# A change to a kernel

A Trainium2 kernel in Tile for eight cores. Each change is traced through the code before it is run; then its result is given, and at the end why.

## The inputs

From the reference program:

~~~python
D_MODEL = 1024
BATCH = 1
SEQ = 256
DEPTH = 2
EPS = 1e-6
GM_WIDTH = 512
GM_GROUPS = 4
GM_GROUP_DIM = GM_WIDTH // GM_GROUPS
GM_CHUNK = 128
SSM_INNER = 1024
SSM_HEAD_DIM = 64
SSM_HEADS = SSM_INNER // SSM_HEAD_DIM
SSM_GROUPS = 2
SSM_STATE = 128
SSM_CONV = 4
SSM_CONV_DIM = SSM_INNER + 2 * SSM_GROUPS * SSM_STATE
SSM_CHUNK = 128
DA_HEADS = 4
DA_HEAD_DIM = 64
DA_V_DIM = 2 * DA_HEAD_DIM
DA_QK_WIDTH = DA_HEADS * 2 * DA_HEAD_DIM
DA_WIDTH = DA_HEADS * DA_V_DIM
ROPE_DIM = DA_HEAD_DIM // 4
ROPE_THETA = 500000.0
Q_BLOCK = 128
N_BRANCH = 3
IN_SIZES = (GM_WIDTH, GM_WIDTH, SSM_INNER, SSM_CONV_DIM, SSM_HEADS, DA_QK_WIDTH, DA_QK_WIDTH, DA_WIDTH, N_BRANCH * D_MODEL)
IN_DIM = sum(IN_SIZES)
FFN_DIM = 2816
FFN_CONV = 3
kernel_name = 'hybrid_gmlp_ssd_diffattn_block'
~~~

The reference program's inputs, by name, type and shape, before any split over the cores:

~~~text
x: bfloat16 [1, 256, 1024]
attn_norm_g: bfloat16 [2, 1024]
w_in: bfloat16 [2, 1024, 8208]
gm_v_norm_g: bfloat16 [2, 512]
gm_w_s: bfloat16 [2, 4, 128, 128]
gm_b_s: bfloat16 [2, 4, 128]
ssm_conv_w: bfloat16 [2, 1536, 4]
ssm_conv_b: bfloat16 [2, 1536]
ssm_dt_bias: bfloat16 [2, 16]
ssm_a_log: bfloat16 [2, 16]
ssm_d: bfloat16 [2, 16]
ssm_norm_g: bfloat16 [2, 1024]
da_q_norm_g: bfloat16 [2, 64]
da_k_norm_g: bfloat16 [2, 64]
da_lambda: bfloat16 [2, 4, 64]
da_subln_g: bfloat16 [2, 128]
w_branch_a: bfloat16 [2, 512, 1024]
w_branch_b: bfloat16 [2, 1024, 1024]
w_branch_c: bfloat16 [2, 512, 1024]
w_out: bfloat16 [2, 1024, 1024]
ffn_norm_g: bfloat16 [2, 1024]
ffn_w_up: bfloat16 [2, 1024, 5632]
ffn_conv_w: bfloat16 [2, 5632, 3]
ffn_conv_b: bfloat16 [2, 5632]
ffn_w_down: bfloat16 [2, 2816, 1024]
~~~

## The kernel

This version passes the check below. Parts that the changes do not touch are left out, as marked.

~~~python
import contextlib
import math
import numpy as np
import ml_dtypes
import concourse.bass as bass
from concourse import mybir
AF = mybir.ActivationFunctionType
ALU = mybir.AluOpType
BF = mybir.dt.bfloat16
F32 = mybir.dt.float32
EPS = 1e-6
L = 2
GROUPS = [list(range(8))]
GC = 0.7978845608028654
def input_shard_spec():
    return {}
def _consts():
    U = np.triu(np.ones((128, 128), np.float32))
    ident = np.eye(128, dtype=np.float32)
    pos = np.arange(256, dtype=np.float32)
    inv = (1.0 / (500000.0 ** (np.arange(0, 16, 2, dtype=np.float32) / 16))).astype(np.float32)
    ang = pos[:, None] * inv[None, :]
    cos, sin = np.cos(ang).astype(np.float32), np.sin(ang).astype(np.float32)
    tab = np.concatenate([cos, cos, -sin, sin], axis=1).reshape(2, 128, 32).transpose(1, 0, 2).reshape(128, 64)
    negL = (U - 1.0) * 1e30
# ... lines 26 to 29 left out
    hi = bf(tab)
    return np.concatenate([hi, bf(tab - hi.astype(np.float32)), bf(ident), bf(U), bf(negL)], axis=1), bf(mask.reshape(256, 256)), tab
def kernel(tc, ins, outs):
    nc = tc.nc
    ins = {k: v[tuple(slice(None) for _ in v.shape)] for k, v in ins.items()}
    V, S, G, T = nc.vector, nc.scalar, nc.gpsimd, nc.tensor
    X = mybir.AxisListType.X
# ... lines 37 to 39 left out
    cf_d = nc.inline_tensor(cf_np, name="cf32")
    pid = nc.sync.partition_id()
    own = nc.tensor.partition_id() % 2
    grp4 = nc.vector.partition_id() // 4 * 4
    with contextlib.ExitStack() as es:
        pool = es.enter_context(tc.sbuf_pool(name="sb", bufs=1))
        wk = es.enter_context(tc.sbuf_pool(name="wk", bufs=1))
        pp = es.enter_context(tc.psum_pool(name="ps", bufs=7))
        pr_ = es.enter_context(tc.psum_pool(name="psr", bufs=1))
        def ps(shape, dt=F32):
            return pp.tile(shape, dt, name="p", tag="p")
        def sb(shape, dt, name, bufs=1):
            return wk.tile(shape, dt, name=name, tag=name, bufs=bufs)
        def P(shape, dt, name, tag=None):
            return pool.tile(shape, dt, name=name, tag=tag) if tag else pool.tile(shape, dt, name=name)
        def bcast(src):
            return src.partition_broadcast(128)
        sd = nc.sync.dma_start
        x_in = ins["x"]
# ... lines 59 to 63 left out
        ident, Ub, negL, ones = (cbt[:, 128 * i:128 * i + 128] for i in range(1, 5))
# ... lines 65 to 74 left out
        prw = P([1, 1164], BF, "prw")
        def row(a, n, src, eng=None):
            (eng or nc.sync).dma_start(out=prw[0:1, a:a + n].rearrange("o (l c) -> o l c", l=L), in_=src.partition_broadcast(1))
        row(0, 128, ins["da_q_norm_g"], nc.gpsimd)
        row(128, 128, ins["da_k_norm_g"], nc.gpsimd)
        nc.gpsimd.dma_start(out=prw[0:1, 640:1152].rearrange("o (l v c) -> o l v c", l=L, v=4), in_=ins["da_lambda"].partition_broadcast(1))
        row(384, 256, ins["da_subln_g"], nc.gpsimd)
        cw = P([128, 2, L, 4], BF, "cw")
        brow = P([1, L, 2, 128], BF, "brow")
        gws = P([128, L, 128], BF, "gws")
        def win_tiles(l):
            return dict(wt=P([128, 8, 578], BF, f"wt{l}"),
                        wx=P([128, 8, 128], BF, f"wx{l}", "wx"), wz=P([128, 8, 128], BF, f"wz{l}", "wz"),
                        wg=P([128, 8, 384], BF, f"wg{l}", "wg"))
        def load_win(l, W, params, what):
            w = ins["w_in"][l].rearrange("(k p) c -> p k c", p=128)
            def d(o, off, n, pieces):
                st = 8 // pieces
                for i in range(pieces):
                    sd(out=o[:, st * i:st * i + st], in_=w[:, st * i:st * i + st, bass.ds(off, n)])
            hd = (pid // 2) * 128
            wt, wx, wg = W["wt"], W["wx"], W["wg"]
            bco = (pid % 4) // 2 * 256 + pid // 4 * 128 + (pid % 2) * 64
            par = []
            if params:
                cbv = ins["ssm_conv_b"]
                par = [
                    lambda: sd(out=tabt[:], in_=cf_d[:, bass.ds((pid % 2) * 32, 32)]),
                    lambda: sd(out=cw[0:64, 1], in_=ins["ssm_conv_w"][:, bass.ds(bco + 1024, 64), :].rearrange("l c k -> c l k")),
                    lambda: sd(out=cw[64:128, 1], in_=ins["ssm_conv_w"][:, bass.ds(bco + 1024, 64), :].rearrange("l c k -> c l k")),
                    lambda: sd(out=brow[:, :, 1, 0:64], in_=cbv[:, bass.ds(bco + 1024, 64)].partition_broadcast(1)),
                    lambda: row(1152, 4, ins["ssm_dt_bias"][:, bass.ds(pid * 2, 2)]),
                    lambda: row(1156, 4, ins["ssm_a_log"][:, bass.ds(pid * 2, 2)]),
                    lambda: sd(out=maskt, in_=mk_d[bass.ds((pid % 2) * 128, 128), :]),
                    lambda: sd(out=cw[:, 0], in_=ins["ssm_conv_w"][:, bass.ds(pid * 128, 128), :].rearrange("l c k -> c l k")),
                    lambda: sd(out=brow[:, :, 0], in_=cbv[:, bass.ds(pid * 128, 128)].partition_broadcast(1)),
                    lambda: row(256, 128, ins["gm_v_norm_g"][:, bass.ds(pid * 64, 64)]),
                    lambda: row(1160, 4, ins["ssm_d"][:, bass.ds(pid * 2, 2)]),
                    lambda: sd(out=rows2[0:2, :], in_=ins["ssm_norm_g"][:, bass.ds(pid * 128, 128)]),
                    lambda: sd(out=rows2[2:4, :], in_=ins["gm_b_s"][:, bass.ds(pid // 2, 1), :].rearrange("l o t -> (l o) t")),
                    lambda: sd(out=gws[:], in_=ins["gm_w_s"][:, bass.ds(pid // 2, 1), :, :].rearrange("l o t s -> t (l o) s")),
                ]
            def p(n=1):
                for _ in range(n):
                    if par:
                        par.pop(0)()
            pieces = dict(
                k=lambda: d(wt[:, :, 0:128], hd + 4112, 128, 1),
                d=lambda: d(wt[:, :, 128:130], pid * 2 + 3584, 2, 1),
                e=lambda: d(wt[:, :, 130:194], bco + 3072, 64, 1),
                q=lambda: d(wt[:, :, 194:322], hd + 3600, 128, 1),
                v=lambda: d(wt[:, :, 322:450], hd + 4624, 128, 1),
                m=lambda: (d(wt[:, :, 450:514], pid * 64 + 512, 64, 1), d(wt[:, :, 514:578], pid * 64, 64, 1)),
                x=lambda: d(wx[:, :, 0:128], pid * 128 + 2048, 128, 1),
                z=lambda: d(W["wz"][:], pid * 128 + 1024, 128, 1),
                a=lambda: d(wg[:, :, 0:128], pid * 128 + 5136, 128, 1),
                b=lambda: d(wg[:, :, 128:256], pid * 128 + 6160, 128, 1),
                c=lambda: d(wg[:, :, 256:384], pid * 128 + 7184, 128, 1),
            )
            for ch in what:
                if ch == ".":
                    p()
                else:
                    pieces[ch]()
            p(len(par))
        def br_tiles(l):
            return (P([128, 8, 128], BF, f"wa{l}"), P([128, 4, 128], BF, f"wc{l}"), P([128, 8, 128], BF, f"wb{l}"), P([128, 1024], BF, f"wo{l}"))
        def load_wa(l):
            cs = bass.ds(pid * 128, 128)
            sd(out=br[l][0][0:64], in_=ins["w_branch_a"][l].rearrange("(k p) c -> p k c", p=64)[:, :, cs])
        def dup_wa(l):
            sd(out=br[l][0][64:128], in_=br[l][0][0:64])
# ... lines 147 to 155 left out
        def load_wo(l):
            cs = bass.ds(pid * 128, 128)
            for i in range(2):
                ks = slice(512 * i, 512 * i + 512)
                sd(out=br[l][3][:, ks], in_=ins["w_out"][l, cs, ks])
        def ffn_tiles(l):
            return P([128, 8, 2, 352], BF, f"wup{l}", "wup"), P([128, 3, 1024], BF, f"wd{l}", "wd")
        def load_up(l, qs, n):
            u = ins["ffn_w_up"][l].rearrange("(k p) c -> p k c", p=128)
            for q in qs:
                for gv in range(2):
                    sd(out=ff[l][0][:, n * q:n * q + n, gv, :], in_=u[:, n * q:n * q + n, bass.ds(pid * 352 + gv * 2816, 352)])
        def load_down(l, js):
            wd, dn = ff[l][1], ins["ffn_w_down"][l]
            for j in js:
                m = 128 if j < 2 else 96
                sd(out=wd[0:m, j, :], in_=dn[bass.ds(pid * 352 + 128 * j, m), :])
        win, br, ff = [None, None], [None, None], [None, None]
        win[0] = win_tiles(0)
        load_win(0, win[0], True, "k.de...q..v.m.x..z.a....c.")
        x32 = P([32, 1024], BF, "x32", "of")
        br[0] = br_tiles(0)
        fcw = P([128, L, 2, 3, 3], BF, "fcw")
        fcb = P([128, L, 2, 3], BF, "fcb")
        fw = ins["ffn_conv_w"].rearrange("l (g c) k -> l g c k", g=2)
        fb = ins["ffn_conv_b"].rearrange("l (g c) -> l g c", g=2)
        def load_fconv(l):
            for gv in range(2):
                sd(out=fcw[:, l, gv, 0:2, :], in_=fw[l, gv, bass.ds(pid * 352, 256), :].rearrange("(j p) k -> p j k", p=128))
                sd(out=fcw[0:96, l, gv, 2, :], in_=fw[l, gv, bass.ds(pid * 352 + 256, 96), :])
                sd(out=fcb[:, l, gv, 0:2], in_=fb[l, gv, bass.ds(pid * 352, 256)].rearrange("(j p) -> p j", p=128))
                sd(out=fcb[0:96, l, gv, 2:3], in_=fb[l, gv, bass.ds(pid * 352 + 256, 96)].unsqueeze(1))
        ff[0] = ffn_tiles(0)
        NS = 16
# ... lines 190 to 207 left out
        bufs = [b] * L
# ... lines 209 to 212 left out
        E = mybir.EngineType
        cc = es.enter_context(tc.collective(replica_groups=GROUPS, shared_outs=shared, sems=NS * L))
        es.enter_context(tc.manual_schedule(engines={E.PE, E.Activation, E.DVE, E.Pool, E.SP}))
        def gather(dst, src, sem, pat="R P F -> S P R F"):
            inc = cc.remote_dma_broadcast_einops(dst, src, remote_sem=sem, repeat=pat)
            return lambda: cc.wait_inc(sem, inc, acquire=[dst])
        def a2a(dst, src, sem):
            inc = cc.remote_dma_broadcast_einops(dst, src, remote_sem=sem, rearrange="R P S F -> S P R F")
            return lambda: cc.wait_inc(sem, inc, acquire=[dst])
# ... lines 222 to 239 left out
        def act_rsqrt(out, in_, n, shape, name):
            t = sb(shape, F32, "rl_" + name)
            S.activation(t[:], in_, AF.Ln, bias=epst[:, 0:1], scale=1.0 / n)
            S.activation(out, t[:], AF.Exp, scale=-0.5)
        def pool_rsqrt(out, ss, eps):
            t = sb([128, 2], F32, "prt", bufs=2)[:, 0:ss.shape[1]]
            G.tensor_scalar(out=t, in0=ss[:], scalar1=eps, scalar2=None, op0=ALU.add)
            G.tensor_tensor(out=out[:], in0=t, in1=mhalf[:, 0:ss.shape[1]], op=ALU.pow)
        def warm(n):
            if n == 0:
                return
            p = ps([128, 512])
            for _ in range(n):
                T.matmul(p[:], lhsT=ident, rhs=cbt[:, 128:640], start=True, stop=True)
# ... lines 254 to 267 left out
        V.scalar_tensor_tensor(out=junk[:, 1, :], in0=xt[:, 1, :], scalar=1.0, in1=xt[:, 1, :], op0=ALU.mult, op1=ALU.mult, accum_out=ss0[:, 1:2])
# ... lines 269 to 276 left out
        V.tensor_scalar(out=pbs[:, 0:128], in0=ppr[:, 0:128], scalar1=0.125, scalar2=None, op0=ALU.mult)
# ... lines 278 to 292 left out
        def setup_rope(l):
            for u in range(3):
                qi = 0 if u == 2 else 1
                A = pbs[:].rearrange("p (q l d) -> p q l d", q=2, l=L)[:, qi, l]
# ... lines 297 to 304 left out
        G.tensor_tensor(out=tabs[:], in0=cbt[:, 0:64], in1=cbt[:, 64:128], op=ALU.add)
# ... lines 306 to 310 left out
        vgh = P([128, L, 64], F32, "vgh")
        gbh = P([128, L], F32, "gbh")
# ... lines 313 to 316 left out
        sgf = P([128, L, 128], F32, "sgf")
        diag = P([128, L, 2, 4, 128], BF, "diag")
        nlam = P([128, L], F32, "nlam")
        gwT = P([128, L, 128], BF, "gwT")
# ... lines 321 to 323 left out
        def setup_conv(i):
            V.tensor_scalar(out=cwf[:, i], in0=cw[:, i], scalar1=0.5, scalar2=None, op0=ALU.mult)
            if i == 0:
                V.tensor_scalar(out=browh[:, :, 0], in0=brow[:, :, 0], scalar1=0.5, scalar2=None, op0=ALU.mult)
            else:
                V.tensor_scalar(out=browh[:, :, 1].rearrange("o l (d c) -> o l d c", d=2), in0=brow[:, :, 1, 0:64].unsqueeze(2).to_broadcast([1, L, 2, 64]), scalar1=0.5, scalar2=None, op0=ALU.mult)
            setup_diag(0, i)
        def setup_diag(l, i):
            for k in range(4):
                V.tensor_scalar(out=diag[:, l, i, k, :], in0=ident, scalar1=cwf[:, i, l, k:k + 1], scalar2=None, op0=ALU.mult)
        def setup_dt():
            p = ps([128, 8])
            T.matmul(p[:], lhsT=onesrow[0:1, 0:128], rhs=prw[0:1, 1152:1160], start=True, stop=True)
            V.tensor_copy(dtbf[:].rearrange("p l h -> p (l h)"), p[:, 0:4])
            S.activation(aneg[:].rearrange("p l h -> p (l h)"), p[:, 4:8], AF.Exp)
# ... lines 339 to 354 left out
        def setup_sgf(q):
            V.tensor_copy(nlam[:], q[:, 0:L])
            for l in range(L):
                V.tensor_scalar(out=sgf[:, l], in0=q[:, L + 128 * l:L + 128 + 128 * l], scalar1=(1.0 - lam_init[l]) * math.sqrt(128.0), scalar2=None, op0=ALU.mult)
        def setup_misc():
            p = ps([128, 128])
            T.matmul(p[:], lhsT=onesrow[0:1, 0:128], rhs=prw[0:1, 256:384], start=True, stop=True)
            V.tensor_scalar(out=vgh[:].rearrange("p l c -> p (l c)"), in0=p[:], scalar1=0.5 * math.sqrt(512.0), scalar2=None, op0=ALU.mult)
        def setup_gw(l):
            pw = ps([128, 128], BF)
            T.transpose(pw[:], gws[:, l, :], ident)
            V.tensor_tensor(out=gwT[:, l, :], in0=pw[:], in1=Ub, op=ALU.mult)
        def sum_norm_send(bufs2, waits, rscale, xc, gcol, B, sems, fill, xname, ld, extra=None):
            x1 = sb([128, 8, 32], F32, xname)
            sq = sb([128, 8, 32], BF, "nsq")
# ... lines 370 to 394 left out
        def hold(eng, bit):
            if eng is S:
                S.copy(bit, onesrow[0:1, 0:1])
            else:
                V.memset(bit, 0.0)
# ... lines 400 to 415 left out
        def layer(l, xc, wait_h, hooks, late, holds, loads):
            sems = cc.sems[NS * l:NS * l + NS]
            B = bufs[l]
            W = win[l]
# ... lines 420 to 436 left out
            vg = sb([128, 2, 256], BF, "vg")
# ... lines 438 to 477 left out
            S.activation(qsq[:, 2, :], pq[:], AF.Square)
            S.copy(qk[:, 2, :], pq[:])
            S.activation(nab[:], nab[:], AF.Ln, bias=1.0)
            for g in (slice(0, 4), slice(4, 6)):
                V.tensor_reduce(out=qss[:, g], in_=qsq6[:, g], axis=X, op=ALU.add)
                G.tensor_tensor(out=qb[:, g, 0:8], in0=qk6[:, g, 8:16], in1=rB[:, g, 0:8], op=ALU.mult)
                G.tensor_tensor(out=qb[:, g, 8:16], in0=qk6[:, g, 0:8], in1=rB[:, g, 8:16], op=ALU.mult)
                V.tensor_tensor(out=qm[:, g], in0=qk6[:, g], in1=rA[:, g], op=ALU.mult)
            if l == 1:
                S.copy(vg[:, 0, :], pv[0][:])
            act_rsqrt(qrs[:], qss[:], 64, [128, 6], "q")
            xb = sb([128, 131], BF, "xbp")
            S.copy(xb[:], pxc[:])
            V.tensor_tensor(out=qm[:, :, 0:16], in0=qm[:, :, 0:16], in1=qb[:], op=ALU.add)
            for g in (slice(0, 4), slice(4, 6)):
                V.tensor_tensor(out=qr6[:, g], in0=qm[:, g], in1=qrs[:, g].unsqueeze(2).to_broadcast([128, g.stop - g.start, 64]), op=ALU.mult)
            S.preload_act_table_set("exp_and_others")
            dt = sb([128, 4], F32, "dt")
            V.scalar_tensor_tensor(out=dt[:], in0=d4, scalar=0.0, in1=nab[:], op0=ALU.max, op1=ALU.add)
            dta = sb([128, 4], F32, "dta")
            V.scalar_tensor_tensor(out=dta[:].rearrange("p (c h) -> p c h", c=2), in0=dt[:].rearrange("p (c h) -> p c h", c=2), scalar=-1.0, in1=aneg[:, l, :].unsqueeze(1).to_broadcast([128, 2, 2]), op0=ALU.mult, op1=ALU.mult)
            dhl = sb([128, 2, 4], BF, "dhl")
            V.tensor_copy(dhl[:, 0, :], dta[:])
            V.tensor_tensor(out=dhl[:, 1, :], in0=dta[:], in1=dhl[:, 0, :], op=ALU.subtract)
            V.tensor_copy(vg[:, 1, :], pv[1][:])
            if l == 0:
                setup_sgf(pnl)
                setup_conv(0)
            xbc0 = sb([128, 256], BF, "xbc0")
            xs0 = sb([128, 256], BF, "xs0")
            pcvb = ps([128, 128])
            T.matmul(pcvb[:], lhsT=browh[:, l, 1, :], rhs=onesrow[:, 0:128], start=True, stop=False)
            for j in range(4):
                T.matmul(pcvb[:], lhsT=diag[:, l, 1, j, :], rhs=xb[:, j:j + 128], start=False, stop=(j == 3))
            xp = ps([128, 256])
            def xproj(a, b):
                for k in range(a, b):
                    T.matmul(xp[:], lhsT=wx[:, k, :], rhs=h[:, k, :], start=(k == 0), stop=(k == 7))
            pqt = ps([128, 3, 128], BF)
            for u in range(3):
                T.transpose(pqt[:, u, :], qr[:, u, :], ident)
            xproj(0, 8)
            qT = sb([128, 3, 128], BF, "qT")
            S.copy(qT[:], pqt[:])
            if l == 0:
                S.copy(vg[:, 0, :], pv[0][:])
            thb = sb([128, 128], BF, "thb")
            S.activation(thb[:], pcvb[:], AF.Tanh)
            bcx = sb([128, 128], BF, "bcx", bufs=2)
            V.scalar_tensor_tensor(out=bcx[:], in0=thb[:], scalar=1.0, in1=pcvb[:], op0=ALU.add, op1=ALU.mult)
            w_bc = gather(B["bc"][:], bcx[:], sems[14 if l == 1 else 10])
            gq = sb([128, 2, 128], F32, "gq")
            G.tensor_tensor(out=gq[:], in0=gin, in1=gin, op=ALU.mult)
            G.tensor_scalar(out=gq[:], in0=gq[:], scalar1=GC * 0.044715, scalar2=GC, op0=ALU.mult, op1=ALU.add)
            G.tensor_tensor(out=gq[:], in0=gq[:], in1=gin, op=ALU.mult)
            psc = [ps([128, 256]), ps([128, 256])]
            for m in range(2):
                T.matmul(psc[m][:], lhsT=ident, rhs=maskt, start=True, stop=False)
            for m in range(2):
                r = slice(64 * m, 64 * m + 64)
                T.matmul(psc[m][:], lhsT=qT[r, 2, :], rhs=qT[r, 0:2, :].rearrange("p c t -> p (c t)"), start=False, stop=True, tile_position=(64 * m, 0))
            S.copy(xbc0[:], xp[:])
            pz = ps([128, 256])
            def zproj(a, b):
                for k in range(a, b):
                    T.matmul(pz[:], lhsT=wz[:, k, :], rhs=h[:, k, :], start=(k == 0), stop=(k == 7))
            tg = sb([128, 3, 256], BF, "tg")
            pg = [None] * 3
            def gate(i, a=0, b=8):
                if a == 0:
                    pg[i] = ps([128, 256])
                for k in range(a, b):
                    T.matmul(pg[i][:], lhsT=wg[:, k, 128 * i:128 * i + 128], rhs=h[:, k, :], start=(k == 0), stop=(k == 7))
            def gate_tanh(i):
                S.activation(tg[:, i, :], pg[i][:], AF.Tanh, scale=0.5)
            pap = ps([128, 132])
            pac, po = pap[:, 128:132], pap[:, 0:128]
            for i in range(2):
                T.matmul(pac, lhsT=Ub, rhs=dhl[:, i, :], start=(i == 0), stop=(i == 1))
            prow = pr_.tile([128, 4, 128], F32, name="prow", tag="prow")
# ... lines 558 to 561 left out
            Pm = sb([128, 2, 256], BF, "Pm")
            sm = sb([128, 2], F32, "sm")
            for m in range(2):
                V.tensor_reduce(out=nmx[:, m:m + 1], in_=psc[m][:], axis=X, op=ALU.max, negate=True)
            for m in range(2):
                S.activation(Pm[:, m, :], psc[m][:], AF.Exp, bias=nmx[:, m:m + 1], accum_out=sm[:, m:m + 1])
            pcv = ps([128, 256])
            T.matmul(pcv[:], lhsT=browh[:, l, 0, :], rhs=onesrow[:], start=True, stop=False)
            for j in range(4):
                sh = 3 - j
                T.matmul(pcv[:, sh:256], lhsT=diag[:, l, 0, j, :], rhs=xbc0[:, 0:256 - sh], start=False, stop=(j == 3))
            zproj(0, 8)
            nacs = sb([128, 4], F32, "nacs")
            V.tensor_scalar(out=nacs[:], in0=pac, scalar1=-1.0, scalar2=None, op0=ALU.mult)
            S.activation(gq[:], gq[:], AF.Tanh)
            uv = sb([128, 2, 128], F32, "uv")
            V.scalar_tensor_tensor(out=uv[:], in0=gq[:], scalar=1.0, in1=gin, op0=ALU.add, op1=ALU.mult)
            holds[0]()
            rsm = sb([128, 2], F32, "rsm")
            dg = sb([128, 2, 128], BF, "dg")
            V.reciprocal(rsm[:], sm[:])
            V.tensor_scalar(out=dg[:, 0, :], in0=ident, scalar1=rsm[:, 0:1], scalar2=None, op0=ALU.mult)
            V.tensor_scalar(out=dg[:, 1, :], in0=ident, scalar1=rsm[:, 1:2], scalar2=nlam[:, l:l + 1], op0=ALU.mult, op1=ALU.mult)
            erow = sb([128, 2, 128], BF, "erow")
            S.activation(erow[:], prow[:, 2:4, :], AF.Exp)
            ssv = sb([128, 2], F32, "ssv", bufs=2)
            jv = sb([128, 64], F32, "jv")
            for c in range(2):
                S.activation(jv[:], uv[:, c, 0:64], AF.Square, accum_out=ssv[:, c:c + 1])
            w_st = gather(B["st"][:], ssv[:], sems[0])
            loads[0]()
            th0 = sb([128, 256], BF, "th0")
            S.activation(th0[:], pcv[:], AF.Tanh)
            ppt = ps([128, 2, 128])
            for kb in range(2):
                for m in range(2):
                    T.matmul(ppt[:, kb, :], lhsT=Pm[:, m, 128 * kb:128 * kb + 128], rhs=dg[:, m, :], start=(m == 0), stop=(m == 1))
            for i in range(4):
                T.matmul(prow[:, i, :], lhsT=ident, rhs=negL, start=False, stop=True, skip_group_check=True)
            V.scalar_tensor_tensor(out=xs0[:], in0=th0[:], scalar=1.0, in1=pcv[:], op0=ALU.add, op1=ALU.mult)
            w_bc()
            bcs = sb([128, 4, 128], BF, "bcs")
            V.tensor_copy(bcs[:], B["bc"][:, bass.ds(grp4, 4), :])
            PT = sb([128, 2, 128], BF, "PT")
            S.copy(PT[:], ppt[:])
            dec = sb([128, 4, 128], BF, "dec")
            def decay(i):
                S.activation(dec[:, i, :], prow[:, i, :], AF.Exp, bias=nacs[:, i:i + 1])
            decay(0)
            decay(1)
            hooks[0]()
            pxb = ps([128, 3, 128], BF)
            pxt, pbt = pxb[:, 0:2], pxb[:, 2]
            for c in range(2):
                T.transpose(pxt[:, c, :], xs0[:, 128 * c:128 * c + 128], ident)
            for i in range(2):
                T.transpose(pbt[:, 64 * i:64 * i + 64], bcs[0:64, i, :], ident[0:64, 0:64])
            pcb = [ps([128, 128]), ps([128, 128])]
            for i in range(2):
                for c in range(2):
                    r = slice(64 * c, 64 * c + 64)
                    T.matmul(pcb[c][:], lhsT=bcs[r, i, :], rhs=bcs[r, 2 + i, :], start=(i == 0), stop=(i == 1), tile_position=(64 * c, 0))
            for kb in range(2):
                T.matmul(po, lhsT=PT[:, kb, :], rhs=va[:, kb, :], start=(kb == 0), stop=(kb == 1))
            xdt = sb([128, 4, 64], BF, "xdt")
            V.tensor_tensor(out=xdt[:], in0=pxt.rearrange("p c (h d) -> p (c h) d", h=2), in1=dt[:].unsqueeze(2).to_broadcast([128, 4, 64]), op=ALU.mult)
            xde = sb([128, 2, 64], BF, "xde")
            V.tensor_tensor(out=xde[:], in0=xdt[:, 0:2, :], in1=dec[:, 0:2, 127:128].to_broadcast([128, 2, 64]), op=ALU.mult)
            poS = sb([128, 128], F32, "poS")
            S.copy(poS[:], po)
            sso = sb([128, 1], F32, "sso")
            jo = sb([128, 128], F32, "jo")
            S.activation(jo[:], poS[:], AF.Square, accum_out=sso[:, 0:1])
            btok = sb([128, 128], BF, "btok")
            S.copy(btok[:], pbt)
            decay(2)
            decay(3)
            tz = sb([128, 256], BF, "tz")
            S.activation(tz[:], pz[:], AF.Tanh, scale=0.5)
            uvg = sb([128, 2, 64], F32, "uvg")
            G.tensor_tensor(out=uvg[:], in0=uv[:, :, 0:64], in1=vgh[:, l, :].unsqueeze(1).to_broadcast([128, 2, 64]), op=ALU.mult)
            w_st()
            sst = sb([128, 2], F32, "sst")
            V.tensor_reduce(out=sst[:], in_=B["st"][:].rearrange("p r c -> p c r"), axis=X, op=ALU.add)
            rsv = sb([128, 2], F32, "rsv")
            pool_rsqrt(rsv, sst, 4 * 512 * EPS)
            vn = sb([128, 2, 64], BF, "vn")
            G.tensor_tensor(out=vn[:], in0=uvg[:], in1=rsv[:].unsqueeze(2).to_broadcast([128, 2, 64]), op=ALU.mult)
            rso = sb([128, 1], F32, "rso")
            pool_rsqrt(rso, sso, 128 * EPS)
            gate(0, 0, 4)
            hooks[1]()
            Ch = sb([128, 2, 2, 128], BF, "Ch")
            V.tensor_tensor(out=Ch[64:128], in0=erow[64:128].unsqueeze(1).to_broadcast([64, 2, 2, 128]), in1=bcs[64:128, 2:4, :].unsqueeze(2).to_broadcast([64, 2, 2, 128]), op=ALU.mult)
            MT = sb([128, 4, 128], BF, "MT")
            for c in range(2):
                V.tensor_tensor(out=MT[:, 2 * c:2 * c + 2, :], in0=dec[:, 2 * c:2 * c + 2, :], in1=pcb[c][:].unsqueeze(1).to_broadcast([128, 2, 128]), op=ALU.mult)
            zs = sb([128, 256], BF, "zs")
            V.scalar_tensor_tensor(out=zs[:], in0=tz[:], scalar=1.0, in1=pz[:], op0=ALU.add, op1=ALU.mult)
            py = ps([128, 256])
            T.matmul(py[:], lhsT=diagd[:, l, :], rhs=xs0[:], start=True, stop=False, skip_group_check=True)
            pst = ps([128, 2, 128])
            for i in range(2):
                T.matmul(pst[64:128, i, :], lhsT=btok[:, 64 * i:64 * i + 64], rhs=xde[:].rearrange("p h d -> p (h d)"), start=True, stop=True, tile_position=(0, 64), skip_group_check=True)
            prev = sb([128, 2, 2, 64], BF, "prev")
            S.copy(prev[64:128].rearrange("p i h d -> p i (h d)"), pst[64:128])
            gate(0, 4, 8)
            yo = sb([128, 2, 128], BF, "yo")
            oaS = [sb([128, 128], BF, f"oaS{i}", bufs=2) for i in range(2)]
            for hh in range(2):
                o = py[64 * hh:64 * hh + 64, :]
                tp = (0, 64 * hh)
                T.matmul(o[:, 0:128], lhsT=xdt[:, hh, :], rhs=MT[:, hh, :], start=False, stop=True, tile_position=tp, skip_group_check=True)
                T.matmul(o[:, 128:256], lhsT=xdt[:, 2 + hh, :], rhs=MT[:, 2 + hh, :], start=False, stop=False, tile_position=tp, skip_group_check=True)
                for i in range(2):
                    T.matmul(o[:, 128:256], lhsT=prev[64:128, i, hh, :], rhs=Ch[64:128, i, hh, :], start=False, stop=(i == 1), tile_position=(64, 64 * hh), skip_group_check=True)
            pm = ps([128, 2, 64])
            T.matmul(pm[:].rearrange("p c d -> p (c d)"), lhsT=gwT[:, l, :], rhs=vn[:].rearrange("p c d -> p (c d)"), start=True, stop=True)
            V.scalar_tensor_tensor(out=yo[:, 0, :], in0=poS[:], scalar=rso[:, 0:1], in1=sgf[:, l, :], op0=ALU.mult, op1=ALU.mult)
            V.scalar_tensor_tensor(out=yo[:, 1, :].rearrange("p (c d) -> p c d", c=2), in0=pm[:], scalar=gbh[:, l:l + 1], in1=uv[:, :, 64:128], op0=ALU.add, op1=ALU.mult)
            pyo = ps([128, 2, 128], BF)
            gate(2, 0, 3)
            for i in range(2):
                T.transpose(pyo[:, i, :], yo[:, i, :], ident)
            S.copy(oaS[0][:], pyo[:, 0, :])
            S.copy(oaS[1][:], pyo[:, 1, :])
            w_o = gather(B["o"][:], oaS[0][:], sems[1])
            w_ya = gather(B["ya"][:], oaS[1][:], sems[6])
            yzg = sb([128, 256], BF, "yzg", bufs=2)
            yz = sb([128, 256], BF, "yz")
            V.tensor_tensor(out=yz[:], in0=py[:], in1=zs[:], op=ALU.mult)
            V.scalar_tensor_tensor(out=yzg[:], in0=py[:], scalar=sngf[:, l:l + 1], in1=zs[:], op0=ALU.mult, op1=ALU.mult)
            w_yz = [gather(B["yz0"][:], yzg[:, 0:128], sems[2]), None]
            ysq = sb([128, 256], BF, "ysq")
            S.activation(ysq[:], yz[:], AF.Square)
            gate(2, 3, 8)
            psy = ps([128, 2])
            for c in range(2):
                T.matmul(psy[:, c:c + 1], lhsT=ysq[:, 128 * c:128 * c + 128], rhs=ones[:, 0:1], start=True, stop=True)
            ssy = sb([128, 2], F32, "ssy", bufs=2)
            S.activation(ssy[:], psy[:], AF.Identity, bias=epss[:, 0:1], scale=1.0 / 1024)
            holds[1]()
            w_sy = gather(B["sy"][:], ssy[:], sems[3])
            w_yz[1] = gather(B["yz1"][:], yzg[:, 128:256], sems[15 if l == 1 else 9])
            loads[1]()
            gate_tanh(0)
            gate_tanh(2)
            hooks[2]()
            gate(1)
            gate_tanh(1)
            S.preload_act_table_set("natural_log_exp_and_others")
            w_o()
            PC = [ps([128, 128]), ps([128, 128])]
            def branch_c(c):
                for hd in range(4):
                    T.matmul(PC[c][:], lhsT=wc[:, hd, :], rhs=B["o"][:, 2 * hd + c, :], start=(hd == 0), stop=(hd == 3))
            branch_c(0)
            w_ya()
            PA = [ps([128, 128]), ps([128, 128])]
            for k in range(8):
                for c in range(2):
                    r = slice(64 * c, 64 * c + 64)
                    T.matmul(PA[c][:], lhsT=wa[r, k, :], rhs=B["ya"][r, k, :], start=(k == 0), stop=(k == 7), tile_position=(64 * c, 0))
            maC = sb([128, 2, 128], F32, "maC")
            maA = sb([128, 2, 128], F32, "maA")
            mrg = sb([128, 2, 128], F32, "mrg")
            tgv = lambda i: tg[:, i, :].rearrange("p (c t) -> p c t", c=2)
            w_sy()
            sty = sb([128, 2], F32, "sty")
            V.tensor_reduce(out=sty[:], in_=B["sy"][:].rearrange("p r c -> p c r"), axis=X, op=ALU.add)
            wup, wd = ff[l]
            rsy = sb([128, 2], BF, "rsy")
            G.tensor_tensor(out=rsy[:], in0=sty[:], in1=mhalf[:], op=ALU.pow)
            def mix_ac(c):
                V.scalar_tensor_tensor(out=maC[:, c, :], in0=tgv(2)[:, c, :], scalar=1.0, in1=PC[c][:], op0=ALU.add, op1=ALU.mult)
                if c == 0:
                    for e in range(2):
# ... lines 739 to 868 left out
        def hook_a0():
            setup_misc()
        def hook_b0():
            setup_gw(0)
            setup_cols()
# ... lines 874 to 879 left out
        def pre_ffn(l):
            for src, dst in ((fcw, fcwf), (fcb, fcbf)):
                G.tensor_copy(dst[:, l, :, 0:2], src[:, l, :, 0:2])
                G.tensor_copy(dst[0:96, l, :, 2], src[0:96, l, :, 2])
        def late0():
            setup_diag(1, 0)
        def late1():
            pre_ffn(0)
            setup_diag(1, 1)
            G.tensor_copy(cbt[0:32, 992:1024], ident[0:32, 0:32])
            setup_rope(1)
# ... lines 891 to 898 left out
        def ld_b0():
            load_up(0, range(4), 2)
            load_down(0, (0,))
            load_fconv(0)
        def ld_c0():
            load_down(0, (1, 2))
            load_win(1, win[1], False, "kdeqvmx")
        def ld_d0():
            load_win(1, win[1], False, "za")
            load_win(1, win[1], False, "cb")
            load_wa(1)
            load_fconv(1)
        def ld_a1():
            load_branch(1)
            dup_wa(1)
            load_wo(1)
        def ld_b1():
            load_up(1, range(4), 2)
        def hold_d0():
            hold(S, win[1]["wz"][0:1, 0, 0:1])
        def hold_c0():
            hold(S, ff[0][1][0:1, 1, 0:1])
            win[1] = win_tiles(1)
        def hold_b1():
            ff[1] = ffn_tiles(1)
            hold(S, ff[1][0][0:1, 0, 0, 0:1])
# ... lines 925 to 932 left out
~~~

## The check

Each version is built for the chip and then run in the instruction-level simulator with its race detector on. The run must end, and the outputs must be finite and agree with the reference within bounds. A version can fail by a data race, a semaphore race, a deadlock, NaN or inf, wrong values, a read of memory that it has not written, or a refusal by the build. The simulator fills memory that was never written with NaN and refuses most reads of bytes that still belong to an earlier tile. Tile gives a tile its slot at its first write; tiles of one tag take their slots in the order in which the code first writes them, while other ready work may be reordered; a deadlock over slots is found when the kernel is built.

## Change 1, to the kernel above

~~~diff
--- before.py
+++ after.py
@@ -41,6 +41,7 @@
     pid = nc.sync.partition_id()
     own = nc.tensor.partition_id() % 2
     grp4 = nc.vector.partition_id() // 4 * 4
+    gpid = nc.gpsimd.partition_id()
     with contextlib.ExitStack() as es:
         pool = es.enter_context(tc.sbuf_pool(name="sb", bufs=1))
         wk = es.enter_context(tc.sbuf_pool(name="wk", bufs=1))
@@ -82,6 +83,12 @@
         cw = P([128, 2, L, 4], BF, "cw")
         brow = P([1, L, 2, 128], BF, "brow")
         gws = P([128, L, 128], BF, "gws")
+        gbco = (gpid % 4) // 2 * 256 + gpid // 4 * 128 + (gpid % 2) * 64 + 1024
+        row(1152, 4, ins["ssm_dt_bias"][:, bass.ds(gpid * 2, 2)], nc.gpsimd)
+        row(1156, 4, ins["ssm_a_log"][:, bass.ds(gpid * 2, 2)], nc.gpsimd)
+        for i in range(2):
+            nc.gpsimd.dma_start(out=cw[64 * i:64 * i + 64, 1], in_=ins["ssm_conv_w"][:, bass.ds(gbco, 64), :].rearrange("l c k -> c l k"))
+        nc.gpsimd.dma_start(out=brow[:, :, 1, 0:64], in_=ins["ssm_conv_b"][:, bass.ds(gbco, 64)].partition_broadcast(1))
         def win_tiles(l):
             return dict(wt=P([128, 8, 578], BF, f"wt{l}"),
                         wx=P([128, 8, 128], BF, f"wx{l}", "wx"), wz=P([128, 8, 128], BF, f"wz{l}", "wz"),
@@ -100,11 +107,6 @@
                 cbv = ins["ssm_conv_b"]
                 par = [
                     lambda: sd(out=tabt[:], in_=cf_d[:, bass.ds((pid % 2) * 32, 32)]),
-                    lambda: sd(out=cw[0:64, 1], in_=ins["ssm_conv_w"][:, bass.ds(bco + 1024, 64), :].rearrange("l c k -> c l k")),
-                    lambda: sd(out=cw[64:128, 1], in_=ins["ssm_conv_w"][:, bass.ds(bco + 1024, 64), :].rearrange("l c k -> c l k")),
-                    lambda: sd(out=brow[:, :, 1, 0:64], in_=cbv[:, bass.ds(bco + 1024, 64)].partition_broadcast(1)),
-                    lambda: row(1152, 4, ins["ssm_dt_bias"][:, bass.ds(pid * 2, 2)]),
-                    lambda: row(1156, 4, ins["ssm_a_log"][:, bass.ds(pid * 2, 2)]),
                     lambda: sd(out=maskt, in_=mk_d[bass.ds((pid % 2) * 128, 128), :]),
                     lambda: sd(out=cw[:, 0], in_=ins["ssm_conv_w"][:, bass.ds(pid * 128, 128), :].rearrange("l c k -> c l k")),
                     lambda: sd(out=brow[:, :, 0], in_=cbv[:, bass.ds(pid * 128, 128)].partition_broadcast(1)),
@@ -172,7 +174,7 @@
                 sd(out=wd[0:m, j, :], in_=dn[bass.ds(pid * 352 + 128 * j, m), :])
         win, br, ff = [None, None], [None, None], [None, None]
         win[0] = win_tiles(0)
-        load_win(0, win[0], True, "k.de...q..v.m.x..z.a....c.")
+        load_win(0, win[0], True, "k.deqv.m..x.z.a....c.")
         x32 = P([32, 1024], BF, "x32", "of")
         br[0] = br_tiles(0)
         fcw = P([128, L, 2, 3, 3], BF, "fcw")
@@ -488,9 +490,12 @@
             act_rsqrt(qrs[:], qss[:], 64, [128, 6], "q")
             xb = sb([128, 131], BF, "xbp")
             S.copy(xb[:], pxc[:])
+            if l == 0:
+                S.copy(vg[:, 0, :], pv[0][:])
             V.tensor_tensor(out=qm[:, :, 0:16], in0=qm[:, :, 0:16], in1=qb[:], op=ALU.add)
             for g in (slice(0, 4), slice(4, 6)):
                 V.tensor_tensor(out=qr6[:, g], in0=qm[:, g], in1=qrs[:, g].unsqueeze(2).to_broadcast([128, g.stop - g.start, 64]), op=ALU.mult)
+            V.tensor_copy(vg[:, 1, :], pv[1][:])
             S.preload_act_table_set("exp_and_others")
             dt = sb([128, 4], F32, "dt")
             V.scalar_tensor_tensor(out=dt[:], in0=d4, scalar=0.0, in1=nab[:], op0=ALU.max, op1=ALU.add)
@@ -499,10 +504,14 @@
             dhl = sb([128, 2, 4], BF, "dhl")
             V.tensor_copy(dhl[:, 0, :], dta[:])
             V.tensor_tensor(out=dhl[:, 1, :], in0=dta[:], in1=dhl[:, 0, :], op=ALU.subtract)
-            V.tensor_copy(vg[:, 1, :], pv[1][:])
             if l == 0:
                 setup_sgf(pnl)
                 setup_conv(0)
+            gq = sb([128, 2, 128], F32, "gq")
+            for c in range(2):
+                G.tensor_tensor(out=gq[:, c], in0=gin[:, c], in1=gin[:, c], op=ALU.mult)
+                G.tensor_scalar(out=gq[:, c], in0=gq[:, c], scalar1=GC * 0.044715, scalar2=GC, op0=ALU.mult, op1=ALU.add)
+                G.tensor_tensor(out=gq[:, c], in0=gq[:, c], in1=gin[:, c], op=ALU.mult)
             xbc0 = sb([128, 256], BF, "xbc0")
             xs0 = sb([128, 256], BF, "xs0")
             pcvb = ps([128, 128])
@@ -519,24 +528,30 @@
             xproj(0, 8)
             qT = sb([128, 3, 128], BF, "qT")
             S.copy(qT[:], pqt[:])
-            if l == 0:
-                S.copy(vg[:, 0, :], pv[0][:])
             thb = sb([128, 128], BF, "thb")
             S.activation(thb[:], pcvb[:], AF.Tanh)
             bcx = sb([128, 128], BF, "bcx", bufs=2)
             V.scalar_tensor_tensor(out=bcx[:], in0=thb[:], scalar=1.0, in1=pcvb[:], op0=ALU.add, op1=ALU.mult)
-            w_bc = gather(B["bc"][:], bcx[:], sems[14 if l == 1 else 10])
-            gq = sb([128, 2, 128], F32, "gq")
-            G.tensor_tensor(out=gq[:], in0=gin, in1=gin, op=ALU.mult)
-            G.tensor_scalar(out=gq[:], in0=gq[:], scalar1=GC * 0.044715, scalar2=GC, op0=ALU.mult, op1=ALU.add)
-            G.tensor_tensor(out=gq[:], in0=gq[:], in1=gin, op=ALU.mult)
             psc = [ps([128, 256]), ps([128, 256])]
             for m in range(2):
                 T.matmul(psc[m][:], lhsT=ident, rhs=maskt, start=True, stop=False)
             for m in range(2):
                 r = slice(64 * m, 64 * m + 64)
                 T.matmul(psc[m][:], lhsT=qT[r, 2, :], rhs=qT[r, 0:2, :].rearrange("p c t -> p (c t)"), start=False, stop=True, tile_position=(64 * m, 0))
+            S.activation(gq[:], gq[:], AF.Tanh)
+            uv = sb([128, 2, 128], F32, "uv")
+            V.scalar_tensor_tensor(out=uv[:], in0=gq[:], scalar=1.0, in1=gin, op0=ALU.add, op1=ALU.mult)
+            holds[0]()
             S.copy(xbc0[:], xp[:])
+            ssv = sb([128, 2], F32, "ssv", bufs=2)
+            jv = sb([128, 64], F32, "jv")
+            for c in range(2):
+                S.activation(jv[:], uv[:, c, 0:64], AF.Square, accum_out=ssv[:, c:c + 1])
+            w_st = gather(B["st"][:], ssv[:], sems[0])
+            loads[0]()
+            w_bc = gather(B["bc"][:], bcx[:], sems[14 if l == 1 else 10])
+            uvg = sb([128, 2, 64], F32, "uvg")
+            G.tensor_tensor(out=uvg[:], in0=uv[:, :, 0:64], in1=vgh[:, l, :].unsqueeze(1).to_broadcast([128, 2, 64]), op=ALU.mult)
             pz = ps([128, 256])
             def zproj(a, b):
                 for k in range(a, b):
@@ -544,7 +559,7 @@
             tg = sb([128, 3, 256], BF, "tg")
             pg = [None] * 3
             def gate(i, a=0, b=8):
-                if a == 0:
+                if a == 0 and i > 0:
                     pg[i] = ps([128, 256])
                 for k in range(a, b):
                     T.matmul(pg[i][:], lhsT=wg[:, k, 128 * i:128 * i + 128], rhs=h[:, k, :], start=(k == 0), stop=(k == 7))
@@ -573,10 +588,6 @@
             zproj(0, 8)
             nacs = sb([128, 4], F32, "nacs")
             V.tensor_scalar(out=nacs[:], in0=pac, scalar1=-1.0, scalar2=None, op0=ALU.mult)
-            S.activation(gq[:], gq[:], AF.Tanh)
-            uv = sb([128, 2, 128], F32, "uv")
-            V.scalar_tensor_tensor(out=uv[:], in0=gq[:], scalar=1.0, in1=gin, op0=ALU.add, op1=ALU.mult)
-            holds[0]()
             rsm = sb([128, 2], F32, "rsm")
             dg = sb([128, 2, 128], BF, "dg")
             V.reciprocal(rsm[:], sm[:])
@@ -584,62 +595,8 @@
             V.tensor_scalar(out=dg[:, 1, :], in0=ident, scalar1=rsm[:, 1:2], scalar2=nlam[:, l:l + 1], op0=ALU.mult, op1=ALU.mult)
             erow = sb([128, 2, 128], BF, "erow")
             S.activation(erow[:], prow[:, 2:4, :], AF.Exp)
-            ssv = sb([128, 2], F32, "ssv", bufs=2)
-            jv = sb([128, 64], F32, "jv")
-            for c in range(2):
-                S.activation(jv[:], uv[:, c, 0:64], AF.Square, accum_out=ssv[:, c:c + 1])
-            w_st = gather(B["st"][:], ssv[:], sems[0])
-            loads[0]()
             th0 = sb([128, 256], BF, "th0")
             S.activation(th0[:], pcv[:], AF.Tanh)
-            ppt = ps([128, 2, 128])
-            for kb in range(2):
-                for m in range(2):
-                    T.matmul(ppt[:, kb, :], lhsT=Pm[:, m, 128 * kb:128 * kb + 128], rhs=dg[:, m, :], start=(m == 0), stop=(m == 1))
-            for i in range(4):
-                T.matmul(prow[:, i, :], lhsT=ident, rhs=negL, start=False, stop=True, skip_group_check=True)
-            V.scalar_tensor_tensor(out=xs0[:], in0=th0[:], scalar=1.0, in1=pcv[:], op0=ALU.add, op1=ALU.mult)
-            w_bc()
-            bcs = sb([128, 4, 128], BF, "bcs")
-            V.tensor_copy(bcs[:], B["bc"][:, bass.ds(grp4, 4), :])
-            PT = sb([128, 2, 128], BF, "PT")
-            S.copy(PT[:], ppt[:])
-            dec = sb([128, 4, 128], BF, "dec")
-            def decay(i):
-                S.activation(dec[:, i, :], prow[:, i, :], AF.Exp, bias=nacs[:, i:i + 1])
-            decay(0)
-            decay(1)
-            hooks[0]()
-            pxb = ps([128, 3, 128], BF)
-            pxt, pbt = pxb[:, 0:2], pxb[:, 2]
-            for c in range(2):
-                T.transpose(pxt[:, c, :], xs0[:, 128 * c:128 * c + 128], ident)
-            for i in range(2):
-                T.transpose(pbt[:, 64 * i:64 * i + 64], bcs[0:64, i, :], ident[0:64, 0:64])
-            pcb = [ps([128, 128]), ps([128, 128])]
-            for i in range(2):
-                for c in range(2):
-                    r = slice(64 * c, 64 * c + 64)
-                    T.matmul(pcb[c][:], lhsT=bcs[r, i, :], rhs=bcs[r, 2 + i, :], start=(i == 0), stop=(i == 1), tile_position=(64 * c, 0))
-            for kb in range(2):
-                T.matmul(po, lhsT=PT[:, kb, :], rhs=va[:, kb, :], start=(kb == 0), stop=(kb == 1))
-            xdt = sb([128, 4, 64], BF, "xdt")
-            V.tensor_tensor(out=xdt[:], in0=pxt.rearrange("p c (h d) -> p (c h) d", h=2), in1=dt[:].unsqueeze(2).to_broadcast([128, 4, 64]), op=ALU.mult)
-            xde = sb([128, 2, 64], BF, "xde")
-            V.tensor_tensor(out=xde[:], in0=xdt[:, 0:2, :], in1=dec[:, 0:2, 127:128].to_broadcast([128, 2, 64]), op=ALU.mult)
-            poS = sb([128, 128], F32, "poS")
-            S.copy(poS[:], po)
-            sso = sb([128, 1], F32, "sso")
-            jo = sb([128, 128], F32, "jo")
-            S.activation(jo[:], poS[:], AF.Square, accum_out=sso[:, 0:1])
-            btok = sb([128, 128], BF, "btok")
-            S.copy(btok[:], pbt)
-            decay(2)
-            decay(3)
-            tz = sb([128, 256], BF, "tz")
-            S.activation(tz[:], pz[:], AF.Tanh, scale=0.5)
-            uvg = sb([128, 2, 64], F32, "uvg")
-            G.tensor_tensor(out=uvg[:], in0=uv[:, :, 0:64], in1=vgh[:, l, :].unsqueeze(1).to_broadcast([128, 2, 64]), op=ALU.mult)
             w_st()
             sst = sb([128, 2], F32, "sst")
             V.tensor_reduce(out=sst[:], in_=B["st"][:].rearrange("p r c -> p c r"), axis=X, op=ALU.add)
@@ -647,27 +604,86 @@
             pool_rsqrt(rsv, sst, 4 * 512 * EPS)
             vn = sb([128, 2, 64], BF, "vn")
             G.tensor_tensor(out=vn[:], in0=uvg[:], in1=rsv[:].unsqueeze(2).to_broadcast([128, 2, 64]), op=ALU.mult)
+            V.scalar_tensor_tensor(out=xs0[:], in0=th0[:], scalar=1.0, in1=pcv[:], op0=ALU.add, op1=ALU.mult)
+            tz = sb([128, 256], BF, "tz")
+            S.activation(tz[:], pz[:], AF.Tanh, scale=0.5)
+            ppt = ps([128, 2, 128])
+            for kb in range(2):
+                for m in range(2):
+                    T.matmul(ppt[:, kb, :], lhsT=Pm[:, m, 128 * kb:128 * kb + 128], rhs=dg[:, m, :], start=(m == 0), stop=(m == 1))
+            for i in range(4):
+                T.matmul(prow[:, i, :], lhsT=ident, rhs=negL, start=False, stop=True, skip_group_check=True)
+            hooks[0]()
+            hooks[1]()
+            pm = ps([128, 2, 64])
+            T.matmul(pm[:].rearrange("p c d -> p (c d)"), lhsT=gwT[:, l, :], rhs=vn[:].rearrange("p c d -> p (c d)"), start=True, stop=True)
+            PT = sb([128, 2, 128], BF, "PT")
+            S.copy(PT[:], ppt[:])
+            dec = sb([128, 4, 128], BF, "dec")
+            def decay(i):
+                S.activation(dec[:, i, :], prow[:, i, :], AF.Exp, bias=nacs[:, i:i + 1])
+            decay(0)
+            w_bc()
+            bcs = sb([128, 4, 128], BF, "bcs")
+            V.tensor_copy(bcs[:], B["bc"][:, bass.ds(grp4, 4), :])
+            pxb = ps([128, 3, 128], BF)
+            pxt, pbt = pxb[:, 0:2], pxb[:, 2]
+            for c in range(2):
+                T.transpose(pxt[:, c, :], xs0[:, 128 * c:128 * c + 128], ident)
+            zs = sb([128, 256], BF, "zs")
+            V.scalar_tensor_tensor(out=zs[:], in0=tz[:], scalar=1.0, in1=pz[:], op0=ALU.add, op1=ALU.mult)
+            for kb in range(2):
+                T.matmul(po, lhsT=PT[:, kb, :], rhs=va[:, kb, :], start=(kb == 0), stop=(kb == 1))
+            for i in range(2):
+                T.transpose(pbt[:, 64 * i:64 * i + 64], bcs[0:64, i, :], ident[0:64, 0:64])
+            pcb = [ps([128, 128]), None]
+            pg[0] = ps([128, 256])
+            py = ps([128, 256])
+            pcb[1] = ps([128, 128])
+            for i in range(2):
+                for c in range(2):
+                    r = slice(64 * c, 64 * c + 64)
+                    T.matmul(pcb[c][:], lhsT=bcs[r, i, :], rhs=bcs[r, 2 + i, :], start=(i == 0), stop=(i == 1), tile_position=(64 * c, 0))
+            yo = sb([128, 2, 128], BF, "yo")
+            oaS = [sb([128, 128], BF, f"oaS{i}", bufs=2) for i in range(2)]
+            poS = sb([128, 128], F32, "poS")
+            S.copy(poS[:], po)
+            sso = sb([128, 1], F32, "sso")
+            jo = sb([128, 128], F32, "jo")
+            S.activation(jo[:], poS[:], AF.Square, accum_out=sso[:, 0:1])
             rso = sb([128, 1], F32, "rso")
             pool_rsqrt(rso, sso, 128 * EPS)
+            decay(1)
+            btok = sb([128, 128], BF, "btok")
+            S.copy(btok[:], pbt)
+            V.scalar_tensor_tensor(out=yo[:, 1, :].rearrange("p (c d) -> p c d", c=2), in0=pm[:], scalar=gbh[:, l:l + 1], in1=uv[:, :, 64:128], op0=ALU.add, op1=ALU.mult)
             gate(0, 0, 4)
-            hooks[1]()
-            Ch = sb([128, 2, 2, 128], BF, "Ch")
-            V.tensor_tensor(out=Ch[64:128], in0=erow[64:128].unsqueeze(1).to_broadcast([64, 2, 2, 128]), in1=bcs[64:128, 2:4, :].unsqueeze(2).to_broadcast([64, 2, 2, 128]), op=ALU.mult)
-            MT = sb([128, 4, 128], BF, "MT")
-            for c in range(2):
-                V.tensor_tensor(out=MT[:, 2 * c:2 * c + 2, :], in0=dec[:, 2 * c:2 * c + 2, :], in1=pcb[c][:].unsqueeze(1).to_broadcast([128, 2, 128]), op=ALU.mult)
-            zs = sb([128, 256], BF, "zs")
-            V.scalar_tensor_tensor(out=zs[:], in0=tz[:], scalar=1.0, in1=pz[:], op0=ALU.add, op1=ALU.mult)
-            py = ps([128, 256])
+            xdt = sb([128, 4, 64], BF, "xdt")
+            V.tensor_tensor(out=xdt[:], in0=pxt.rearrange("p c (h d) -> p (c h) d", h=2), in1=dt[:].unsqueeze(2).to_broadcast([128, 4, 64]), op=ALU.mult)
+            xde = sb([128, 2, 64], BF, "xde")
+            V.tensor_tensor(out=xde[:], in0=xdt[:, 0:2, :], in1=dec[:, 0:2, 127:128].to_broadcast([128, 2, 64]), op=ALU.mult)
+            pyo = ps([128, 2, 128], BF)
+            T.transpose(pyo[:, 1, :], yo[:, 1, :], ident)
+            S.copy(oaS[1][:], pyo[:, 1, :])
+            w_ya = gather(B["ya"][:], oaS[1][:], sems[6])
+            decay(2)
+            decay(3)
             T.matmul(py[:], lhsT=diagd[:, l, :], rhs=xs0[:], start=True, stop=False, skip_group_check=True)
             pst = ps([128, 2, 128])
             for i in range(2):
                 T.matmul(pst[64:128, i, :], lhsT=btok[:, 64 * i:64 * i + 64], rhs=xde[:].rearrange("p h d -> p (h d)"), start=True, stop=True, tile_position=(0, 64), skip_group_check=True)
             prev = sb([128, 2, 2, 64], BF, "prev")
             S.copy(prev[64:128].rearrange("p i h d -> p i (h d)"), pst[64:128])
+            MT = sb([128, 4, 128], BF, "MT")
+            def mt(c):
+                V.tensor_tensor(out=MT[:, 2 * c:2 * c + 2, :], in0=dec[:, 2 * c:2 * c + 2, :], in1=pcb[c][:].unsqueeze(1).to_broadcast([128, 2, 128]), op=ALU.mult)
+            mt(0)
+            Ch = sb([128, 2, 2, 128], BF, "Ch")
+            V.tensor_tensor(out=Ch[64:128], in0=erow[64:128].unsqueeze(1).to_broadcast([64, 2, 2, 128]), in1=bcs[64:128, 2:4, :].unsqueeze(2).to_broadcast([64, 2, 2, 128]), op=ALU.mult)
+            mt(1)
+            V.scalar_tensor_tensor(out=yo[:, 0, :], in0=poS[:], scalar=rso[:, 0:1], in1=sgf[:, l, :], op0=ALU.mult, op1=ALU.mult)
             gate(0, 4, 8)
-            yo = sb([128, 2, 128], BF, "yo")
-            oaS = [sb([128, 128], BF, f"oaS{i}", bufs=2) for i in range(2)]
+            gate_tanh(0)
             for hh in range(2):
                 o = py[64 * hh:64 * hh + 64, :]
                 tp = (0, 64 * hh)
@@ -675,18 +691,10 @@
                 T.matmul(o[:, 128:256], lhsT=xdt[:, 2 + hh, :], rhs=MT[:, 2 + hh, :], start=False, stop=False, tile_position=tp, skip_group_check=True)
                 for i in range(2):
                     T.matmul(o[:, 128:256], lhsT=prev[64:128, i, hh, :], rhs=Ch[64:128, i, hh, :], start=False, stop=(i == 1), tile_position=(64, 64 * hh), skip_group_check=True)
-            pm = ps([128, 2, 64])
-            T.matmul(pm[:].rearrange("p c d -> p (c d)"), lhsT=gwT[:, l, :], rhs=vn[:].rearrange("p c d -> p (c d)"), start=True, stop=True)
-            V.scalar_tensor_tensor(out=yo[:, 0, :], in0=poS[:], scalar=rso[:, 0:1], in1=sgf[:, l, :], op0=ALU.mult, op1=ALU.mult)
-            V.scalar_tensor_tensor(out=yo[:, 1, :].rearrange("p (c d) -> p c d", c=2), in0=pm[:], scalar=gbh[:, l:l + 1], in1=uv[:, :, 64:128], op0=ALU.add, op1=ALU.mult)
-            pyo = ps([128, 2, 128], BF)
-            gate(2, 0, 3)
-            for i in range(2):
-                T.transpose(pyo[:, i, :], yo[:, i, :], ident)
+            T.transpose(pyo[:, 0, :], yo[:, 0, :], ident)
             S.copy(oaS[0][:], pyo[:, 0, :])
-            S.copy(oaS[1][:], pyo[:, 1, :])
             w_o = gather(B["o"][:], oaS[0][:], sems[1])
-            w_ya = gather(B["ya"][:], oaS[1][:], sems[6])
+            gate(2, 0, 4)
             yzg = sb([128, 256], BF, "yzg", bufs=2)
             yz = sb([128, 256], BF, "yz")
             V.tensor_tensor(out=yz[:], in0=py[:], in1=zs[:], op=ALU.mult)
@@ -694,7 +702,7 @@
             w_yz = [gather(B["yz0"][:], yzg[:, 0:128], sems[2]), None]
             ysq = sb([128, 256], BF, "ysq")
             S.activation(ysq[:], yz[:], AF.Square)
-            gate(2, 3, 8)
+            gate(2, 4, 8)
             psy = ps([128, 2])
             for c in range(2):
                 T.matmul(psy[:, c:c + 1], lhsT=ysq[:, 128 * c:128 * c + 128], rhs=ones[:, 0:1], start=True, stop=True)
@@ -704,24 +712,23 @@
             w_sy = gather(B["sy"][:], ssy[:], sems[3])
             w_yz[1] = gather(B["yz1"][:], yzg[:, 128:256], sems[15 if l == 1 else 9])
             loads[1]()
-            gate_tanh(0)
             gate_tanh(2)
             hooks[2]()
             gate(1)
             gate_tanh(1)
             S.preload_act_table_set("natural_log_exp_and_others")
-            w_o()
+            w_ya()
             PC = [ps([128, 128]), ps([128, 128])]
-            def branch_c(c):
-                for hd in range(4):
-                    T.matmul(PC[c][:], lhsT=wc[:, hd, :], rhs=B["o"][:, 2 * hd + c, :], start=(hd == 0), stop=(hd == 3))
-            branch_c(0)
-            w_ya()
             PA = [ps([128, 128]), ps([128, 128])]
             for k in range(8):
                 for c in range(2):
                     r = slice(64 * c, 64 * c + 64)
                     T.matmul(PA[c][:], lhsT=wa[r, k, :], rhs=B["ya"][r, k, :], start=(k == 0), stop=(k == 7), tile_position=(64 * c, 0))
+            def branch_c(c):
+                for hd in range(4):
+                    T.matmul(PC[c][:], lhsT=wc[:, hd, :], rhs=B["o"][:, 2 * hd + c, :], start=(hd == 0), stop=(hd == 3))
+            w_o()
+            branch_c(0)
             maC = sb([128, 2, 128], F32, "maC")
             maA = sb([128, 2, 128], F32, "maA")
             mrg = sb([128, 2, 128], F32, "mrg")
~~~

### Trace

1. Hunks in order.
 - (a) `gpid`: a partition id on the Pool engine.
 - (b) Five Pool-queue DMAs into `prw[1152:1160]`, `cw[:, 1]`, `brow[:, :, 1, 0:64]`; the five sync versions leave `par`.
 - (c) The load string for layer 0 changes.
 - (d) The copies of `pv[0]` and `pv[1]` into `vg` move up.
 - (e) `gq` moves up and is split by `c`.
 - (f) tanh of `gq`, `uv`, `holds[0]`, `ssv`, the `st` gather on `sems[0]`, `loads[0]` and `uvg` move up; the `bc` gather goes behind `st`.
 - (g) `gate` no longer creates `pg[0]`.
 - (h) The middle is reordered: `w_st`, `rsv`, `vn`, `hooks[0]`, `hooks[1]`, `pm`, `w_bc`, the attention output, the scan; new order of tag `p` tiles.
 - (i) `ya` is sent before `o`; `gate(2)` is cut at 4; `gate_tanh(0)` is earlier; `w_ya` and branch A come before `w_o` and branch C.

2. Pool DMAs. `gbco` equals `bco + 1024`. For id 7: 3//2*256 + 1*128 + 1*64 + 1024 = 1472, and 1472 + 64 = 1536 = `SSM_CONV_DIM`, so in range. `gpid * 2` with 2 elements ends at 16 = `SSM_HEADS`. The sync versions copied the same sources to the same BF tiles, and the Trainium skill gives casting to SWDGE only, so there is no dtype question in moving to Pool. Destinations are disjoint from `cw[:, 0]`, `brow[:, :, 0]` and `prw[1160:1164]`. Readers such as `setup_dt` are emitted after the writes.

3. Load string. `par` held 14 entries and now holds 9. The dots in `"k.deqv.m..x.z.a....c."` number 1+1+2+1+1+4+1 = 11, and `p(len(par))` drains any rest. The string has no `b`, as the old one had none; that piece comes from lines left out and is not touched. `bco` is still defined and used by piece `e`. Every removed lambda has a Pool replacement.

4. `vg` and `gq`. Does `gin[:, c]` see data? `gin` is defined in left-out lines. If it is a view of `vg`, then `S.copy(vg[:, 0, :], pv[0][:])` and `V.tensor_copy(vg[:, 1, :], pv[1][:])` are now both emitted before the first `gq` instruction, in layer 0 and layer 1 alike. Between the new and old places of the copies no printed matmul writes `pv`, so `pv` was already complete at the new places. GpSimd ops here take SBUF operands, since the old `gq` read `gin` on Pool as well. The order closes this.

5. PSUM slots, seven of tag `p`, counted at first writes.
 - At `ppt`: `pz`, `pap`, `ppt` are live, because `pcv` has its last read at `xs0`, emitted earlier, and `psc` at `Pm`.
 - Hook tiles are transient. At `pm`: `pz`, `pap`, `ppt`, `pm`, four.
 - At `pxb`: `ppt` ended with `PT`; `pz`, `pap`, `pm`, `pxb`.
 - First writes then are `pcb[0]` and `pcb[1]`: with `pap`, `pm`, `pxb`, five. Even counting `pg[0]` and `py` from their `tile()` calls gives seven.
 - `pg[0]` follows after `S.copy(poS[:], po)` and the `yo[:, 1, :]` read of `pm`: `pxb`, `pcb` twice, `pg[0]`.
 - At `pyo`: `pxb` has been read by `btok` and `xdt`; four live. `py` makes five, `pst` six.
 - At `pg[2]`: `pcb` ended with `mt(0)`, `mt(1)` and `pg[0]` with `gate_tanh(0)`.
 No first write needs a release emitted after it.

6. Bank sharing in `pyo`. `T.transpose(pyo[:, 1, :], ...)`, then `S.copy(oaS[1][:], pyo[:, 1, :])`, and much later a transpose into `pyo[:, 0, :]`. Does PE write a bank that ScalarE reads? It is one tile, whose accesses by two engines Tile serializes. These BF transposes overwrite and do not accumulate, so the cleared bits cost nothing. `pap` holds `pac`, read by `nacs` before `po` is written.

7. Accumulation in `py`. `start=True` comes from `diagd`, then only `start=False` matmuls follow. `pst`, `pg[0]` and `pyo` are other tiles, hence other banks. `gate(0, 0, 4)` and `gate(0, 4, 8)` keep `start=(k == 0)`, and `pg[0]` is assigned before the first call. `gate(2, 0, 4)` creates its tile since `i > 0`.

8. Gathers. `st` uses `sems[0]`, `bc` 10 or 14, `ya` 6, `o` 1; each has its own number and its own wait, so exchanging the issue order does not mix counts among these. `w_bc()` still precedes the `bcs` copy, `w_st()` the `sst` reduce, `w_ya()` the `PA` matmuls, `w_o()` `branch_c(0)`. All cores run the same order, and in it no wait precedes its send.

9. `holds[0]` still precedes `loads[0]`. For layer 1 a hold such as `hold_b1` waits for readers of the layer 0 `wup`, which are emitted in layer 0. Which hold is passed where is left out; nothing printed makes an earlier hold wait for a later instruction.

10. Moved `uvg`. The line is `G.tensor_tensor(out=uvg[:], in0=uv[:, :, 0:64], in1=vgh[:, l, :]...)`. `uv` is written just above. Who writes `vgh`? It is created by `vgh = P([128, L, 64], F32, "vgh")`; the one printed write is in `setup_misc`: `V.tensor_scalar(out=vgh[:].rearrange(...), in0=p[:], ...)`, for both layers at once. The one printed call of `setup_misc` is `def hook_a0(): setup_misc()`.

11. When does that hook run in layer 0? `layer` takes `hooks` and calls `hooks[0]()`, `hooks[1]()`, `hooks[2]()`. The functions are named `hook_a0`, `hook_b0` and `hook_c0`; the tuple is in left-out lines, and the names fit those three places. In the old body `hooks[0]()` followed `decay(1)` and `uvg` came after `tz`, so `vgh` was written first. In the new body the order is: `bc` gather, `uvg`, then `pz`, `Pm`, `pcv`, `w_st`, `vn`, `ppt`, and only then `hooks[0]()`.

12. Would `hook_b0` or a later hook save it? `hook_b0` calls `setup_gw(0)` and `setup_cols`; both hooks now precede `pm`, which covers `gwT` for the `pm` matmul, and `gbh` too if `setup_cols` writes it. `vgh` alone is read ahead of them. Tile adds a dependency on accesses already traced, so a later write cannot order itself before an earlier read. At l = 0 the Pool engine reads `vgh[:, 0, :]` with no prior write, and the tile has not even a slot. At l = 1 the data would be present.

13. Remaining moves: `erow`, `Ch`, `MT`, `xde` read `dec[:, 0:2]` after `decay(0)` and `decay(1)`; `mt(1)` follows `decay(2)` and `decay(3)`; `yo[:, 0, :]` follows `rso`; `sgf` and `nlam` come from `setup_sgf`, emitted earlier.

14. Weighing. Slots, banks, semaphores and the Pool DMAs close. One fault remains, the same on every schedule: in layer 0 `uvg` reads `vgh` before `setup_misc` writes it. It hangs on `hook_a0` being `hooks[0]`, which naming and the old order support. The forecast is a refused read of unwritten memory; were it let through, NaN would follow through `vn`.

Verdict before the run: it reads memory that it has not written, or goes out of bounds (chance of passing: 9 in 100).

### Result

The version read memory that it had not written, or went out of bounds.

~~~text
concourse.bass_interp.WorkerFailure: Worker process crashed during simulation: 5 (exit code 1), 6 (exit code 1), 8 (exit code 1)
Worker 5 raised RuntimeError: Attempt to read data for sbuf tensor vgh_290 (id: 69) accessed memory that's uninitialized
(The other workers' errors are in this exception's `raised`, and on stderr.)
~~~

## Trying a fix

Steps 10 to 12 found it. The message's `vgh_290` (id 69), uninitialized on worker 5, is the tile that layer 0's moved `uvg` reads before `setup_misc` fills it; workers 6 and 8 crashed too, their errors unprinted. The repair must run `setup_misc` before `uvg`, once.

~~~diff
--- before.py
+++ after.py
@@ -551,4 +551,6 @@
             loads[0]()
             w_bc = gather(B["bc"][:], bcx[:], sems[14 if l == 1 else 10])
+            if l == 0:
+                setup_misc()
             uvg = sb([128, 2, 64], F32, "uvg")
             G.tensor_tensor(out=uvg[:], in0=uv[:, :, 0:64], in1=vgh[:, l, :].unsqueeze(1).to_broadcast([128, 2, 64]), op=ALU.mult)
@@ -875,5 +877,5 @@
                 V.tensor_scalar(out=diagd[:, l, :], in0=ident, scalar1=dcol[:, l:l + 1], scalar2=None, op0=ALU.mult)
         def hook_a0():
-            setup_misc()
+            pass
         def hook_b0():
             setup_gw(0)
~~~

`setup_misc` writes `vgh` for both layers before `uvg` reads it, and `uvg`, `vn` and the sends keep their new places. Its one PSUM tile now comes after both `psc` tiles and before `pz`; `xp`, `pqt` and `pcvb` have had their reads emitted, so the seven slots suffice. `gwT` is likely filled by `hooks[1]` before `pm`. The remaining risk is a fault further on, in the reordered gathers or in left-out lines, that the crash hid. Chance of passing: 79 in 100.

The patched version passed the check.

The run confirms that calling `setup_misc` before `uvg` cures the fault, though the patched version was not run on a chip. Nothing of the change is given up; the PSUM tile, matmul and Vector write of `setup_misc` move ahead of `pz`, and `hook_a0` becomes empty. That `hooks[1]` fills `gwT` was a guess at the left-out tuple. Moving `uvg` and `vn` behind `hooks[0]()` was another possible place, which no run tested.

## Why change 1 failed

The deciding rule comes from Tile's tracing: in straight code like this, a dependency that Tile itself adds from the accesses points to an access already traced, so a write emitted later does not hold a read back. Before the change `hooks[0]()` stood after `decay(1)`, ahead of `uvg`, and that order likely protected the read; the tuple of hooks is left out.

On a chip (not run) the multiply would take whatever SBUF held, so `uvg`, `vn` and the gMLP branch of layer 0 would be wrong. That is harm, not only an objection of the checker.

The trace in hindsight. Steps 10 to 12 decided it. Step 11 guessed from names that `hook_a0` is `hooks[0]`, the tuple being left out. The patched version does not settle that, since it calls `setup_misc()` directly in layer 0 and passes wherever `hook_a0` stands. The name `hook_c0` that step 11 cites is not printed either.

Step 5 holds on a recount: `zs`, the last printed reader of `pz`, is emitted before the `pcb` matmuls, so five tiles are live there, and seven with `pg[0]` and `py` counted from their `tile()` calls.

Step 13 is false in "`erow`, `Ch`, `MT`, `xde` read `dec[:, 0:2]`": of these only `MT` and `xde` read `dec`. `erow` reads `prow[:, 2:4, :]` and is emitted ahead of `decay(0)`, and `Ch` reads `erow` and `bcs`. The slip does not touch the verdict.

Steps 4 (`gin`), 9 (holds) and 12 (`gbh`, `setup_cols`) rested on left-out lines. The patched version keeps the slot order of the layer's own tiles and the moved gathers, and it passed with them; only the tile `p` of `setup_misc` has a new place among them.

To carry over. When a reordering moves a read of a setup tile such as `vgh` earlier in a layer, find the call that writes the tile, hooks included, and check that it is still emitted before the read in every layer that reads the tile, the first one above all.
